# A change to a kernel

A Trainium2 kernel in raw Bass for eight cores. Each change is traced through the code before it is run; then its result is given, and at the end why.

## The inputs

From the reference program:

~~~python
D_MODEL = 2048
BATCH = 1
SEQ = 256
DEPTH = 1
DEC_BATCH = 8
DEC_SEQ = 4
PAST_LEN = 2048
PAGE_SIZE = 128
HEAD_DIM = 128
MLSTM_HEADS = 8
GDN_HEADS = 8
MLSTM_WIDTH = MLSTM_HEADS * HEAD_DIM
GDN_WIDTH = GDN_HEADS * HEAD_DIM
MIX_WIDTH = MLSTM_WIDTH + GDN_WIDTH
CONV_W = 4
N_META = 16
CHUNK = 64
D_FF = -(-8 * D_MODEL // (3 * 256)) * 256
EPS = 1e-6
IN_SIZES = (MLSTM_WIDTH,) * 4 + (MLSTM_HEADS,) * 2 + (GDN_WIDTH,) * 4 + (GDN_HEADS,) * 2
IN_COLS = sum(IN_SIZES)
kernel_name = "hymba_mlstm_gdn_decode_step"
_drawn_inputs = setup_inputs
def setup_inputs(seed: int = 0) -> dict:
    key = jax.random.key(seed)
    ks = jax.random.split(key, 32)
    f32 = jnp.float32
    nrm = lambda k, shape, s: jax.random.normal(k, shape, f32) * s
    gain = lambda k, shape: 1.0 + 0.05 * jax.random.normal(k, shape, f32)
    dt = jnp.exp(jax.random.uniform(ks[20], (DEPTH, GDN_HEADS), f32, np.log(1e-3), np.log(1e-1)))
    return {
        "x_prompt": nrm(ks[0], (BATCH, SEQ, D_MODEL), 1.0),
        "x_sample": nrm(ks[1], (DEC_BATCH, DEC_SEQ, D_MODEL), 1.0),
        "state_mlstm_C": nrm(ks[2], (DEPTH, DEC_BATCH, MLSTM_HEADS, HEAD_DIM, HEAD_DIM), 0.1),
        "state_mlstm_n": nrm(ks[3], (DEPTH, DEC_BATCH, MLSTM_HEADS, HEAD_DIM), 0.5),
        "state_mlstm_m": 2.0 + nrm(ks[4], (DEPTH, DEC_BATCH, MLSTM_HEADS), 1.0),
        "state_gdn_S": nrm(ks[5], (DEPTH, DEC_BATCH, GDN_HEADS, HEAD_DIM, HEAD_DIM), 0.05),
        "state_gdn_conv": nrm(ks[6], (DEPTH, DEC_BATCH, CONV_W - 1, 3 * GDN_WIDTH), 0.5),
        "meta_tokens": nrm(ks[7], (N_META, D_MODEL), 1.0),
        "norm_pre_mix": gain(ks[8], (DEPTH, D_MODEL)),
        "norm_post_mix": gain(ks[9], (DEPTH, D_MODEL)),
        "norm_pre_ffn": gain(ks[10], (DEPTH, D_MODEL)),
        "norm_post_ffn": gain(ks[11], (DEPTH, D_MODEL)),
        "w_in": nrm(ks[12], (DEPTH, D_MODEL, IN_COLS), D_MODEL ** -0.5),
        "mlstm_b_i": nrm(ks[13], (DEPTH, MLSTM_HEADS), 0.1),
        "mlstm_b_f": 3.0 + nrm(ks[14], (DEPTH, MLSTM_HEADS), 0.5),
        "mlstm_norm": gain(ks[15], (DEPTH, MLSTM_HEADS, HEAD_DIM)),
        "gdn_conv_w": nrm(ks[16], (DEPTH, CONV_W, 3 * GDN_WIDTH), CONV_W ** -0.5),
        "gdn_A_log": jnp.log(jax.random.uniform(ks[17], (DEPTH, GDN_HEADS), f32, 1.0, 16.0)),
        "gdn_dt_bias": jnp.log(jnp.expm1(dt)),
        "gdn_norm": gain(ks[18], (DEPTH, GDN_HEADS, HEAD_DIM)),
        "w_out": nrm(ks[19], (DEPTH, MIX_WIDTH, D_MODEL), MIX_WIDTH ** -0.5),
        "w_gate_up": nrm(ks[21], (DEPTH, D_MODEL, 2 * D_FF), D_MODEL ** -0.5),
        "w_down": nrm(ks[22], (DEPTH, D_FF, D_MODEL), D_FF ** -0.5),
    }
def setup_inputs(seed=0):
    import zlib
    import numpy as np
    out = dict(_drawn_inputs(seed))
    spreads = {}
    factors = {}
    for name, (base, spread) in spreads.items():
        noise = np.random.default_rng([zlib.crc32(name.encode()), seed]).standard_normal(out[name].shape)
        drawn = base * np.exp(spread * noise) if base else spread * noise
        out[name] = __import__('jax').numpy.asarray(drawn.astype(out[name].dtype))
    for name, factor in factors.items():
        out[name] = (out[name] * factor).astype(out[name].dtype)
    return out
~~~

## The kernel

This version passes the check below. Parts that the changes do not touch are left out, as marked.

~~~python
from contextlib import ExitStack
import numpy as np
import concourse.bass as bass
from concourse import mybir
F32 = mybir.dt.float32
F32R = mybir.dt.float32r
U8 = mybir.dt.uint8
ALU = mybir.AluOpType
ACT = mybir.ActivationFunctionType
CORES = 8
P = 128
D = 2048
KT = D // P
H = 8
DEC = 4
META, SEQ = 16, 256
NP = META + SEQ
OWN_P = SEQ // CORES
OWN = OWN_P + DEC
TAPS = 4
HALO = TAPS - 1
TU = NP + DEC
FRONT = 16
T = FRONT + TU
TP = 3 * P
OWN0 = T - OWN
HQ = HALO + OWN
LO = 64
# ... lines 29 to 34 left out
SMALL = 6
# ... lines 36 to 41 left out
CNS = CN + P
TRO = 300
STAGE_W = HALO + NP + HALO + DEC
SAMPLE_AT = HALO + NP + HALO
YW = STAGE_W - HALO
# ... lines 47 to 53 stand in the diff
    return [(0, 0, P), (1, P, P)] + ([(2, 2 * P, OWN if s <= 2 else OWN_P)] if s < OWN_P else [])
def width(lv):
    return sum(n for _, _, n in extents(lv))
def constant_tables():
    j = np.arange(P)
    pos = np.arange(TP)
    sample = pos >= T - DEC
    cols = {"ident": np.eye(P), "ones": np.ones((P, P)), "mean": np.full((P, P), 1.0 / P)}
    cols["ident3"] = np.concatenate([np.eye(P)[:, :n] for _, _, n in TILE], 1)
# ... lines 63 to 68 left out
    cols["cap_strict"] = np.concatenate([cap(t, np.arange(s, s + n), True) for t, s, n in TILE], 1)
    cols["cap_own"] = np.concatenate([cap(t, own, False) for t, _, _ in TILE], 1)
    group = np.where(j < OWN_P, 0, np.where(j < OWN, 1, 2))
    cols["group"] = np.stack([group == g for g in range(2)], 1) * 1.0
    cols["sel"] = ((j[:, None] % LO) == np.arange(HQ)[None, :]) * 1.0
    cols["sel_own"] = ((j[:, None] % HQ) == np.arange(HQ)[None, :]) * 1.0
    at, out, n = {}, [], 0
    for k, v in cols.items():
# ... lines 77 to 92 left out
    tile_start = start.copy()
# ... lines 94 to 97 left out
def valid_rows(core):
    v = np.ones((H, TU), np.float32)
# ... lines 100 to 103 left out
class Steps:
    def __init__(self, sem, names):
        self.sem, self.names, self.done = sem, names.split(), 0
    def at(self, it, name):
        return it * len(self.names) + self.names.index(name) + 1
    def step(self, name):
        assert self.names[self.done % len(self.names)] == name, (name, self.names[self.done % len(self.names)])
        self.done += 1
        return self.sem, 1
def need(eng, *steps):
    for c, it, name in steps:
        if it >= 0:
            eng.wait_ge(c.sem, c.at(it, name))
# ... lines 117 to 137 left out
    where, before, last = [], [], [-1] * early
# ... lines 139 to 155 left out
RAW_AT, RAW_BEFORE = places(RAW_SLOTS, LATE_RAW, (MIX_AT,) + STATES_AT)
RAW_USE = [RAW_AT[:u + 1].count(RAW_AT[u]) for u in range(UNITS)]
HI_AHEAD = HI_SLOTS
HI_COUNT = {u: u + 1 for u in range(UNITS)}
HI_AT = {u: u % HI_SLOTS for u in range(UNITS)}
# ... lines 161 to 167 stand in the diff
LAST_ROUND = [x + (x + 1) // 2 if isinstance(x, int) else x for x in ROUND]
ROUNDS = [FIRST_ROUND] + [ROUND] * (H - 2) + [LAST_ROUND]
def parts_before(order):
    n, found = 0, {}
    for x in order:
        if isinstance(x, int):
            n += x
        else:
            found[x] = n
# ... lines 177 to 183 stand in the diff
        def sem(name):
            return ctx.enter_context(nc.semaphore(name))
        raw_w = ExitStack()
        raw = [sb(f"raw{i}", [P, 2048], F32, raw_w) for i in range(RAW_SLOTS)]
        raw_w.close()
        wlo = [sb(f"wlo{i}", [P, 2048], F32R) for i in range(RAW_SLOTS)]
        whi = [sb(f"whi{i}", [P, 2048], F32R) for i in range(HI_SLOTS)]
        proj = ExitStack()
        u_hl = sb("u_hl", [P, KT, 2, TU], F32R, proj)
        proj.close()
        late_w = ExitStack()
        raw += [sb(f"raw{RAW_SLOTS + i}", [P, 2048], F32, late_w) for i in range(LATE_RAW)]
        late_w.close()
        wlo += [sb(f"wlo{RAW_SLOTS + i}", [P, 2048], F32R, late_w) for i in range(LATE_RAW)]
        x_own = sb("x_own", [P, KT, OWN], F32, late_w)
        late_w.close()
        ctx.enter_context(nc.sbuf_tensor("u_room", [P, max(2 * KT * TU, LATE_RAW * 2048 + KT * OWN)], F32))
        u_own = sb("u_own", [P, KT, 2, HQ], F32R)
        sel_r = sb("sel_r", [2 * HQ, HQ])
        wg = ExitStack()
        wg_raw = sb("wg_raw", [P, KT, 4 * H], F32, wg)
        wg_hi, wg_lo = sb("wg_hi", [P, KT, 4 * H], F32R, wg), sb("wg_lo", [P, KT, 4 * H], F32R, wg)
        wg.close()
# ... lines 207 to 209 left out
        norms = sb("norms", [P, 4 * KT + 2 * H])
        eps_c = sb("eps_c", [P, 2])
        convw = sb("convw", [P, TAPS * 3 * H])
        conv_in = sb("conv_in", [P, 3, H, HALO])
        conv_out = sb("conv_out", [P, 3, H, 2 * HALO])
        s_ctx = ExitStack()
        states = sb("states", [P, H, CNS], F32, s_ctx)
        p_states = sb("p_states", [P, H, CNS], F32, s_ctx)
        s_ctx.close()
        raw_states = [sb(f"raw_states{i}", [P, 2048], F32, s_ctx) for i in range(len(STATES_AT))]
        s_ctx.close()
        wlo_states = [sb(f"wlo_states{i}", [P, 2048], F32R, s_ctx) for i in range(len(STATES_AT))]
        s_ctx.close()
        ctx.enter_context(nc.sbuf_tensor("states_room", [P, 2 * H * CNS], F32))
        r_all, r_ffn = sb("r_all", [P, TU]), sb("r_ffn", [P, 1])
        cols = sb("cols", [P, 3, GATE_COLS, H])
        colg = sb("colg", [P, 4, H])
        rows_b = sb("rows_b", [H, B_W])
        m_out = sb("m_out", [H, 2])
        def C(name, rows=P):
            a, b = CONST_AT[name]
            return cst[0:rows, a:b]
        ident, ones, mean = C("ident"), C("ones"), C("mean")
        m_ctx = ExitStack()
# ... lines 234 to 245 left out
        late_m = ExitStack()
        l_ = lambda name, shape, dt=F32: sb(name, shape, dt, late_m)
        kn, qn, qeg = l_("kn", [P, TP]), l_("qn", [P, OWN]), l_("qeg", [P, OWN])
        dec, dec_own = l_("dec", [P, T]), l_("dec_own", [P, OWN])
        nat, pb, tinv, uinv = (l_(n, [P, TP]) for n in ("nat", "pb", "tinv", "uinv"))
# ... lines 251 to 257 stand in the diff
        qi, den, h_sum = l_("qi", [P, DEC]), l_("den", [P, 1]), l_("h_sum", [P, 1])
        hm, hsq, m_mix = l_("hm", [P, P]), l_("hsq", [P, P]), l_("m_mix", [P, OWN])
        late_m.close()
        row_ctx = ExitStack()
        r_ = lambda name, shape, dt=F32: sb(name, shape, dt, row_ctx)
        yf, li = r_("yf", [H, 3, T]), r_("li", [H, T])
        la_ctx = ExitStack()
        la = sb("la", [H, 3, T], F32, la_ctx)
        la_ctx.close()
        b_row, m_row, g_row = (r_(n, [H, T]) for n in ("b_row", "m_row", "g_row"))
        beta = r_("beta", [H, 2, T])
        gates = r_("gates", [4 * H, TU])
        col_src = r_("col_src", [H, GATE_COLS, TP])
        row_ctx.close()
        m_ctx.close()
        x_ctx = ExitStack()
        x_t = sb("x_t", [P, KT, TU], F32, x_ctx)
        x_ctx.close()
        f_ctx = ExitStack()
        f_ = lambda name, shape, dt=F32: sb(name, shape, dt, f_ctx)
        y_rows = f_("y_rows", [LO + OWN, D])
        u2 = f_("u2", [P, KT, LO + OWN], F32R)
        h_st = f_("h_st", [P, 2, 4, LO + OWN], F32R)
        gu_rows = f_("gu_rows", [LO + OWN, 2, 512])
        x1, zw, zsq = f_("x1", [P, KT, OWN]), f_("zw", [P, KT, OWN]), f_("zsq", [P, KT, OWN])
        zr, sums, sums2 = f_("zr", [P, OWN]), f_("sums", [P, 2, OWN]), f_("sums2", [P, LO + OWN])
        fe, fa, fh = f_("fe", [P, 4, OWN]), f_("fa", [P, 4, OWN]), f_("fh", [P, 4, OWN])
        extra_w = ExitStack()
        raw.append(sb(f"raw{len(raw)}", [P, 2048], F32, extra_w))
        extra_w.close()
        wlo.append(sb(f"wlo{len(wlo)}", [P, 2048], F32R, f_ctx))
        f_ctx.close()
        raw += raw_states
        wlo += wlo_states
        ctx.enter_context(nc.sbuf_tensor("m_room", [P, 10400], F32))
        row_c = sb("row_c", [H, 2, T])
        valid = sb("valid", [H, 2, TU])
        bias8 = sb("bias8", [H, 4])
        mp = sb("mp", [H, 1])
        m8 = sb("m8", [H, 1])
        a_neg = sb("a_neg", [H, 1])
        psum = ctx.enter_context(nc.psum_tensor("psum", [P, 8, 512], F32))
        raw_in = [sem(f"raw_in{i}") for i in range(RAW_PLACES)]
        last_in = [sem(f"last_in{i}") for i in range(LAST_PARTS)]
        hi_done, lo_done, unit_done = sem("hi_done"), sem("lo_done"), sem("unit_done")
# ... lines 303 to 308 stand in the diff
        a_dve = Steps(sem("a_dve"), "xn0 xn1 xn2 xn3 ulo wgl gates selr z0 z1 z2 z3 li0 li1 yf0 yf1 yf2 an lf lb sp lfv lgv bsc gsc c t8 mx ng msc rown it wlp wls ngg kh0 kh1 kh2 kh3"
                      + " gb gown egi nb bc mo cols cg0 cg1 cg2 cg3")
        a_pe = Steps(sem("a_pe"), "gates ss sel cols")
        ev = Steps(sem("ev"), "t tqq tqs tqz tqm")
        kv = Steps(sem("kv"), "gk gv mk mv")
        n_pe = Steps(sem("n_pe"), "tq")
        n_pool = Steps(sem("n_pool"), "padq pad save saveq samp sampq")
        n_conv = Steps(sem("n_conv"), " ".join(f"c{c}{i}" for c in "kqv" for i in range(1, TAPS)))
        n_dve = Steps(sem("n_dve"), "kp ks qp qs vp vs")
        n_act = Steps(sem("n_act"), "q0 k0 k1 k2 k3 esq v0 v1 v2 v3")
# ... lines 319 to 325 stand in the diff
        m_act = Steps(sem("m_act"), "exp kw0 kw1 kw2 kw3 v01 v2 absd h hsq ln rs hr cp mixhi")
        m_dve = Steps(sem("m_dve"), "e0 e1 e2 pm qi dmax drec cn mix mixlo")
        o_act = Steps(sem("o_act"), "rows0 rows2 sq0 sq1 ln r uhia uhib sqx ln2 r2")
        o_dve = Steps(sem("o_dve"), "rows1 rows3 suma zwa sumb zwb zra xa uwa zrb xb uloa uwb ulob sum2 sum3")
        o_bank = Steps(sem("o_bank"), "b0 b1 b2")
        o_pe = Steps(sem("o_pe"), "sel0 sel1 sel2 sel3 ss ss2")
        f_act = Steps(sem("f_act"), "g e l s hi")
        f_dve = Steps(sem("f_dve"), "u a h lo")
        f_pe = Steps(sem("f_pe"), "sel")
        e_act = Steps(sem("e_act"), "rows0 rows2 sq0 sq1 ln r")
        e_dve = Steps(sem("e_dve"), "rows1 rows3 suma zwa sumb zwb zra ya zrb yb")
        e_pe = Steps(sem("e_pe"), "sel0 sel1 sel2 sel3 ss")
# ... lines 338 to 377 left out
        weights8 = lambda n: norms[:, n * KT:n * KT + KT].rearrange("p (b k) -> p b k", b=2).unsqueeze(3).to_broadcast([P, 2, 8, OWN])
        each_tile = lambda t: t[:, :].unsqueeze(1).to_broadcast([P, KT, OWN])
        spread = lambda t, n: t.unsqueeze(1).to_broadcast([P, n, OWN])
# ... lines 381 to 383 left out
        def _(sp):
            for q in range(4):
                sp.dma_start(x_t[:, 4 * q:4 * q + 4, :], A["x_t"][:, 4 * q:4 * q + 4, :]).then_inc(x_in[q], 16)
            sp.dma_start(wg_raw[:, :, :], A["w_gates"]).then_inc(gates_in, 16)
            for u in range(UNITS):
                if u == 5:
                    sp.dma_start(states[:, :, :], A["states"]).then_inc(states_in, 16)
                if u == MIX_AT:
                    sp.wait_ge(ffn_pads, 1)
                if u in STATES_AT:
                    sp.wait_ge(states_out, 16 * 2 * H)
                if RAW_BEFORE[u] >= 0:
                    sp.wait_ge(unit_done, RAW_BEFORE[u] + 1)
                if u < U_OUT:
                    src = A["w_in"][u]
                elif u < U_FF:
                    src = A["w_out"][OUT_ORDER[u - U_OUT]]
                else:
                    kind, g, i = FF_ORDER[u - U_FF]
                    src = A["w_gate_up"][8 * g + i] if kind == "gu" else A["w_down"][4 * g + i]
                for n, (a, b) in enumerate(parts_of(u)):
                    sp.dma_start(raw[RAW_AT[u]][:, a:b], src[:, a:b]).then_inc(arrival(u, n)[0], 16)
                if u == 1:
                    for dst, name in ((convw, "convw"), (conv_in, "conv_in"), (row_c, "scan"),
                                      (valid, "valid"), (bias8, "bias8"), (mp, "m_in")):
                        src = A[name]
                        sp.dma_start(dst[tuple(slice(None) for _ in src.shape)], src).then_inc(small_in, 16)
                if RAW_BEFORE[u] == U_OUT - 1 > RAW_BEFORE[u - 1]:
                    sp.dma_start(x_own[:, :, :], A["x_own"]).then_inc(x_own_in, 16)
                if u == 4:
                    sp.dma_start(joins[:, :, :], A["joins"]).then_inc(joins_in, 16)
            for n, name in enumerate("ab"):
                need(sp, (e_dve, 0, "y" + name))
                sp.dma_start(O["y_t"][:, 8 * n:8 * n + 8, :], zw[:, 8 * n:8 * n + 8, :]).then_inc(y_stored, 16)
            sp.wait_ge(stored, 16 * 2)
            sp.wait_ge(y_stored, 16 * 2)
        @block.gpsimd
        def _(pool):
            pool.memset(eps_c[:, 0:1], EPS)
            pool.memset(eps_c[:, 1:2], 1.0).then_inc(*a_pool.step("eps"))
            for q in (0, 1):
                need(pool, (a_dve, 0, f"xn{q}"))
                pool.tensor_tensor(four(x_t, q), four(x_t, q), four(x_t, q), ALU.mult).then_inc(*a_pool.step(f"sq{q}"))
            need(pool, (a_pe, 0, "ss"))
# ... lines 428 to 433 left out
            def cached_rows(h):
                need(pool, (n_conv, h - 1, "cv3"))
                pool.wait_ge(small_in, 16 * SMALL)
# ... lines 437 to 439 left out
                need(pool, (kv, h, "gv"))
                pool.tensor_copy(conv_out[:, 1:3, h, 0:HALO], stage[:, :, NP:NP + HALO]).then_inc(*n_pool.step("save"))
                pool.tensor_copy(conv_out[:, 0, h, 0:HALO], stage_q[:, OWN_P:OWN_P + HALO]).then_inc(*n_pool.step("saveq"))
                pool.tensor_copy(conv_out[:, 1:3, h, HALO:], stage[:, :, STAGE_W - HALO:STAGE_W]).then_inc(*n_pool.step("samp"))
                pool.tensor_copy(conv_out[:, 0, h, HALO:], stage_q[:, HQ:HQ + HALO]).then_inc(*n_pool.step("sampq"))
# ... lines 445 to 455 stand in the diff
            pool.memset(v_tok[:, :, P:CN], 1.0)
            pool.memset(pb[:, :], 0.0)
            identities(0)
            pool.dma_start(O["m"], m_out[:, :]).then_inc(stored, 16)
            for h in range(H):
# ... lines 461 to 466 stand in the diff
            need(pool, (g_dve, H - 1, "mixlo"), (m_dve, H - 1, "mixlo"), (g_act, H - 1, "mixhi"), (m_act, H - 1, "mixhi"))
            store_states(H - 1)
            pool.memset(u2[:, :, OWN:LO].bitcast(F32), 0.0)
            pool.memset(sums2[:, OWN:LO], 0.0)
            pool.memset(h_st[:, :, :, OWN:LO].bitcast(F32), 0.0).then_inc(ffn_pads, 1)
            need(pool, (n_pool, H - 1, "sampq"))
            pool.dma_start(O["conv"], conv_out[:, :, :, :]).then_inc(stored, 16)
        @block.scalar
        def _(act):
            act.add_instruction(mybir.InstLoadActFuncSet(name=nc.get_next_instruction_name(), act_func_set_id=EXP_LN_SET,
                                                         engine=mybir.EngineType.Activation))
            act.dma_start(norms[:, :], A["norms"]).then_inc(norms_in, 16)
            act.dma_start(cst[:, :], A["table"]).then_inc(const_in, 16)
# ... lines 480 to 487 left out
            a = runner(a_act, 0)
            act.wait_ge(norms_in, 16)
            for q in range(4):
# ... lines 491 to 493 left out
                ins.then_inc(*a_act.step(f"uh{q}"))
            a("uo", u_own[:, :, 0, :], u_hl[:, :, 0, TU - HQ:TU].bitcast(F32), ACT.Copy)
            act.wait_ge(gates_in, 16)
            a("wgh", wg_hi[:, :, :], wg_raw[:, :, :], ACT.Copy, dep=False)
            for q in (2, 3):
                a(f"sq{q}", four(x_t, q), four(x_t, q), ACT.Square, (a_dve, 0, f"xn{q}"), dep=False)
# ... lines 500 to 502 left out
            a("ln", r_all[:, :], psum[:, 3, 0:TU], ACT.Ln, (a_pe, 0, "ss"), scale=1.0 / KT, bias=eps)
# ... lines 504 to 509 left out
            def own_columns(h):
# ... lines 511 to 515 left out
                need(act, (g_dve, h - 2, "gate"), (m_dve, h - 2, "qi"), (m_pe, h - 2, "num"))
                s("tqz", zo[:, h % 2, :, :], t[:, 1::2, HALO:HQ], ACT.Copy, dep=False)
                s("tqm", qm[:, h % 2, :], t[:, 2, HALO:HQ], ACT.Copy, dep=False, scale=QS)
            def first_tap(h, c):
# ... lines 520 to 527 left out
                act.wait_ge(small_in, 16 * SMALL)
# ... lines 529 to 536 left out
            def squares_kq(h):
                runner(n_act, h)("esq", sq[:, :], cs[:, 0, :], ACT.Square, (n_dve, h, "qs"), (g_dve, h - 1, "qn"))
            act.wait_ge(small_in, 16 * SMALL)
            a("ea", a_neg[:, :], bias8[:, 3:4], ACT.Exp, dep=False)
            split_hi(act, 5)
            a("abs", la[:, :, FRONT:T], yf[:, :, FRONT:T], ACT.Abs, (a_dve, 0, "yf2"))
            a("exp", la[:, :, FRONT:T], la[:, :, FRONT:T], ACT.Exp, scale=-1.0)
            a("ln1", la[:, :, FRONT:T], la[:, :, FRONT:T], ACT.Ln, bias=eps_c[0:H, 1:2])
            a("bexp", beta[:, 0, :], yf[:, 2, :], ACT.Exp, (a_dve, 0, "lb"))
            split_hi(act, 6)
            own_rows(0)
            a("iexp", rows_b[:, B_IN:B_W], rows_b[:, B_IN:B_W], ACT.Exp, (a_dve, 0, "it"))
            a("em", col_src[:, 6, OWN0:T], m_row[:, OWN0:T], ACT.Exp, (a_dve, 0, "msc"), scale=-1.0)
            a("eg", beta[:, 1, :], g_row[:, :], ACT.Exp, (a_dve, 0, "gsc"))
            a("end", rows_b[:, B_E:B_E + 1], g_row[:, 2 * P - 1:2 * P], ACT.Exp)
            a("wl", col_src[:, 1, 0:T], col_src[:, 1, 0:T], ACT.Exp, (a_dve, 0, "wls"))
            split_hi(act, 7)
            a("kh", col_src[:, 5, 0:T], col_src[:, 5, 0:T], ACT.Exp, (a_dve, 0, "kh3"))
# ... lines 555 to 580 left out
            for h in range(H):
# ... lines 582 to 584 left out
                b4, b5, b6, b7 = (psum[:, n, :] for n in range(4, 8))
# ... lines 586 to 687 left out
            e("ln", zr[:, :], psum[:, 2, 0:OWN], ACT.Ln, (e_pe, 0, "ss"), scale=1.0 / KT, bias=eps)
            e("r", zr[:, :], zr[:, :], ACT.Exp, scale=-0.5)
        @block.tensor
        def _(pe):
            def mm(out, a, b, start=True, stop=True):
                return pe.matmul(out, a, b, start=start, stop=stop, skip_group_check=True)
# ... lines 694 to 701 left out
            def squares(q):
                need(pe, (a_pool if q < 2 else a_act, 0, f"sq{q}"))
                for k in range(4 * q, 4 * q + 4):
                    ins = mm(psum[:, 3, 0:TU], mean, x_t[:, k, :], k == 0, k == KT - 1)
# ... lines 706 to 708 left out
            need(pe, (a_dve, 0, "wgl"))
            for k in range(KT):
                if k % 4 == 0:
                    need(pe, (a_dve, 0, f"xn{k // 4}"))
                ins = all_tokens(psum[0:4 * H, 7, 0:TU], wg_hi[:, k, :], wg_lo[:, k, :], k, k == 0, k == KT - 1)
            ins.then_inc(*a_pe.step("gates"))
            squares(3).then_inc(*a_pe.step("ss"))
            def unit_part(h, part):
# ... lines 717 to 720 left out
                if i in T_UNITS:
                    if i == T0 and at == 0:
                        need(pe, (ev, h - 1, "tqm"), (a_dve, 0, "ulo"))
# ... lines 724 to 733 left out
                for k in (2 * at, 2 * at + 1):
                    ins = all_tokens(psum[:, bank, 0:TU], w_hi(n, k * P, k * P + P), w_lo(n, k * P, k * P + P), k, k == 0, k == KT - 1)
                if at == 7:
                    ins.then_inc(unit_done, 1)
            def transpose_own(h):
                need(pe, (ev, h, "t"), (a_dve, 0, "selr"))
# ... lines 740 to 742 left out
            def out_part(x, bank):
# ... lines 744 to 747 left out
                need(pe, (g_dve, h, "mixlo"), (m_dve, h, "mixlo"), (kv, H - 1, "mv"), (ev, H - 1, "tqm"), (a_pool, 0, "once"))
# ... lines 749 to 755 left out
            need(pe, (a_dve, 0, "gates"))
            for q in range(4):
                ins = mm(psum[0:H, 3 + q, 0:TU], ident[0:4 * H, q * H:q * H + H], gates[:, :])
# ... lines 759 to 763 left out
            def token_columns():
                need(pe, (a_dve, 0, "bc"), (a_act, 0, "kh"))
                for t in range(3):
                    for q in range(GATE_COLS):
                        c0 = (t * GATE_COLS + q) * H
                        ins = mm(psum[:, 7, c0:c0 + H], col_src[:, q, t * P:t * P + P], ident[0:H, 0:H])
                ins.then_inc(*a_pe.step("cols"))
            def round_steps(h):
                b4, b5, b6, b7 = (psum[:, n, :] for n in range(4, 8))
                PT, UT = 0, T // 2
                tile = lambda t: slice(t * P, t * P + P)
                tokens = lambda t: slice(t * P, t * P + TILE[t][2])
                S_in = states[:, h, CN:CNS]
# ... lines 777 to 786 stand in the diff
                        mm(b4[0:n, s0:s0 + n], kn[:, tokens(t)], kn[:, s0:s0 + n])
                    mm(b4[0:OWN, T:T + OWN], kn[:, tokens(2)], qn[:, :]).then_inc(*g_pe.step("kk"))
                def trv():
                    need(pe, (n_dve, h, "vs"), (g_act, h, "kh3"))
                    for t, s0, n in TILE:
# ... lines 792 to 798 stand in the diff
                def p(lv):
                    def go():
                        need(pe, (g_dve, h, f"t{lv - 1}"))
                        if lv == LEVELS - 1:
                            for _, s0, n in extents(lv):
                                m = s0 + n // 2
                                ins = mm(b4[n // 2:n, s0 // 2:m - s0 // 2], nat[0:n // 2, m:s0 + n], tinv[0:n // 2, s0:m])
                            ins.then_inc(*g_pe.step(f"p{lv}"))
                            return
                        for t, s0, n in extents(lv):
                            ins = mm(b4[0:n, s0 // 2:(s0 + n) // 2], nat[0:n, s0:s0 + n], halves(tinv, lv, 0, s0, n)[0:n])
                        ins.then_inc(*g_pe.step(f"p{lv}"))
                    return go
                def q(lv):
                    def go():
                        need(pe, (g_dve, h, f"p{lv}"), (g_dve, h, f"u{lv - 1}"), (g_dve, h - 1, "sp"))
                        if lv == LEVELS - 1:
                            for _, s0, n in extents(lv):
                                m = s0 + n // 2
                                ins = mm(b6[0:n // 2, UT + s0 // 2:UT + m - s0 // 2], pb[n // 2:n, s0:m], uinv[n // 2:n, m:s0 + n])
                            ins.then_inc(*g_pe.step(f"q{lv}"))
                            return
                        for t, s0, n in extents(lv):
                            ins = mm(b6[0:n, PT + s0 // 2:PT + (s0 + n) // 2], uinv[0:n, s0:s0 + n], halves(pb, lv, 0, s0, n)[0:n])
                        for t, s0, n in extents(lv) if lv >= DVE_LEVELS else ():
                            ins = mm(b6[:, UT + s0 // 2:UT + (s0 + n) // 2], pb[:, tile(t)], halves(uinv, lv, 1, s0, n))
                        ins.then_inc(*g_pe.step(f"q{lv}"))
                    return go
                def w0():
                    need(pe, (g_act, h, "vb2"), (g_dve, h, f"u{LEVELS - 1}"))
                    mm(b5[:, 0:P], uinv[:, 0:P], vb_tok[:, 0, :]).then_inc(*g_pe.step("w0"))
                def s1():
                    need(pe, (g_act, h, "w0"))
                    mm(b6[:, 0:P], kh_tok[:, 0, :], wv[:, 0, :]).then_inc(*g_pe.step("s1"))
                def x1():
                    need(pe, (g_act, h, "s1"))
                    mm(b4[:, 0:P], kn[:, P:2 * P], chunk[:, 0, :]).then_inc(*g_pe.step("x1"))
                def w1():
                    need(pe, (g_dve, h, "x1"))
                    mm(b5[:, P:2 * P], uinv[:, P:2 * P], vb_tok[:, 1, :]).then_inc(*g_pe.step("w1"))
                def s2():
                    need(pe, (g_act, h, "w1"))
                    mm(b6[:, P:2 * P], kh_tok[:, 1, :], wv[:, 1, :]).then_inc(*g_pe.step("s2"))
                def x2():
                    need(pe, (g_dve, h, "s2"))
                    pe.wait_ge(states_in, 16)
                    mm(b4[0:OWN_P, 0:P], kn[:, OWN0:OWN0 + OWN_P], chunk[:, 1, :])
                    mm(b4[OWN_P:OWN, 0:P], kn[:, OWN0 + OWN_P:T], S_in).then_inc(*g_pe.step("x2"))
                def w2():
                    need(pe, (g_dve, h, "x2"))
                    mm(b5[0:OWN, 2 * P:3 * P], uinv[0:OWN, 2 * P:T], vb_tok[0:OWN, 2, :]).then_inc(*g_pe.step("w2"))
                def o():
                    need(pe, (g_act, h, "w2"))
                    a = P + OWN
                    mm(b4[:, a:a + OWN], wv[0:OWN, 2, :], dec_own[0:OWN, :], True, False)
                    mm(b4[:, a:a + OWN_P], chunk[:, 1, :], qeg[:, 0:OWN_P], False, False)
                    mm(b4[:, a + OWN_P:a + OWN], S_in, qeg[:, OWN_P:OWN], False, True).then_inc(*g_pe.step("o"))
                def st():
                    mm(b6[:, 2 * P:3 * P], kh_tok[0:OWN, 2, :], wv[0:OWN, 2, :])
                    mm(b6[:, 3 * P:4 * P], kh_tok[0:OWN, 3, :], wv[0:OWN, 2, :]).then_inc(*g_pe.step("st"))
                def ms():
                    need(pe, (g_act, h, "osq"))
                    mm(b4[:, P + 2 * OWN:P + 3 * OWN], mean, osq[:, :]).then_inc(*g_pe.step("ms"))
                def m_trk():
                    need(pe, (kv, h, "mk"), (m_dve, h - 1, "mix"), (a_dve, 0, "cols"))
                    for t, s0, n in TILE:
                        ins = pe.transpose(b7[0:n, tile(t)], km[:, s0:s0 + n], ident)
                    ins.then_inc(*m_pe.step("trk"))
                def m_sc():
# ... lines 868 to 871 left out
                def m_trv():
                    need(pe, (kv, h, "mv"), (m_act, h, "kw3"))
                    for t, s0, n in TILE:
                        ins = pe.transpose(b7[0:n, tile(t)], vm[:, s0:s0 + n], ident)
                    ins.then_inc(*m_pe.step("trv"))
                def m_num():
                    need(pe, (m_act, h, "v2"), (m_dve, h, "qi"))
# ... lines 879 to 882 left out
                def m_st():
                    need(pe, (m_act, h, "h"))
                    for t, _, n in TILE:
                        mm(b7[:, 0:CN], kw[0:n, t, :], v_tok[0:n, t, :], t == 0, t == 2)
                    mm(b7[:, CN:2 * CN], kw[0:OWN, 3, :], v_tok[0:OWN, 2, :]).then_inc(*m_pe.step("st"))
# ... lines 888 to 894 stand in the diff
                return steps
            for h in range(H):
                last = h == H - 1
                steps, part = round_steps(h), 0
                for x in ROUNDS[h]:
                    if not isinstance(x, int):
                        steps[x]()
# ... lines 902 to 910 left out
            def to_channels(n, bank, counter, act_rows, dve_rows):
                need(pe, (dve_rows if n % 2 else act_rows, 0, f"rows{n}"))
                for k in range(4 * n, 4 * n + 4):
                    ins = mm(psum[:, bank + k // 8, (k % 8) * OWN:(k % 8) * OWN + OWN], y_rows[:, k * P:k * P + P], C("sel", LO + OWN)[:, 0:OWN])
                ins.then_inc(*counter.step(f"sel{n}"))
            def mean_square(bank, counter, dve_steps):
# ... lines 917 to 919 left out
                ins.then_inc(*counter.step("ss"))
# ... lines 921 to 929 left out
            def hidden(g):
                need(pe, (f_act, g, "g"), (f_dve, g, "u"), (f_dve, g - 1, "h"))
                for half in range(2):
                    for j in range(4):
                        ins = mm(psum[:, 2 + half, j * OWN:j * OWN + OWN], gu_rows[:, half, j * P:j * P + P], C("sel", LO + OWN)[:, 0:OWN])
                ins.then_inc(*f_pe.step("sel"))
            for i, (kind, g, j) in enumerate(FF_ORDER):
                u = U_FF + i
                pe.wait_ge(*lo_of(u))
                if kind == "gu":
# ... lines 940 to 943 left out
                    for kk in range(2):
                        k = 2 * j + kk
                        for half in range(2):
                            ins = own_tokens(half, u2[:, k, :], OWN, u, 1024 * kk + 512 * half, k == 0, k == KT - 1)
# ... lines 948 to 966 left out
        def _(dve):
            copy, tt, ts, stt = dve.tensor_copy, dve.tensor_tensor, dve.tensor_scalar, dve.scalar_tensor_tensor
# ... lines 969 to 974 left out
            a = runner(a_dve, 0)
            dve.memset(psum[:, 6:8, :], 0.0)
            dve.wait_ge(norms_in, 16)
            for q in range(4):
                dve.wait_ge(x_in[q], 16)
                need(dve, (a_act, 0, f"uh{q}"))
                for k in range(4 * q, 4 * q + 4):
                    ins = stt(u_hl[:, k, 1, :], x_t[:, k, :], norms[:, k:k + 1], u_hl[:, k, 0, :].bitcast(F32), ALU.mult, ALU.subtract)
                ins.then_inc(*a_dve.step(f"xn{q}"))
# ... lines 984 to 989 left out
            dve.wait_ge(small_in, 16 * SMALL)
# ... lines 991 to 1027 left out
            a("lfv", tt, yf[:, 0, F], yf[:, 0, F], valid[:, 0, :], ALU.mult)
            a("lgv", stt, yf[:, 1, F], yf[:, 1, F], a_neg[:, 0:1], valid[:, 0, :], ALU.mult, ALU.mult)
            a("bsc", dve.tensor_tensor_scan, b_row[:, :], row_c[:, 0, :], yf[:, 0, :], 0.0, ALU.mult, ALU.add)
            a("gsc", dve.tensor_tensor_scan, g_row[:, :], row_c[:, 1, :], yf[:, 1, :], 0.0, ALU.mult, ALU.add)
            a("c", tt, col_src[:, 0, 0:T], li[:, :], b_row[:, :], ALU.subtract)
            take(0, GK)
            s0 = slice(T - DEC, T - DEC + 1)
            a("t8", tt, m8[:, :], yf[:, 0, s0], mp[:, :], ALU.add)
            a("mx", tt, li[:, s0], li[:, s0], m8[:, :], ALU.max)
            a("ng", dve.memset, yf[:, 0, s0], NEG)
            a("msc", dve.tensor_tensor_scan, m_row[:, :], yf[:, 0, :], li[:, :], 0.0, ALU.add, ALU.max)
            r_at = lambda n: rows_b[:, B_R + n:B_R + n + 1]
            a("rown", tt, rows_b[:, B_R:B_IN], b_row[:, OWN0:T], m_row[:, OWN0:T], ALU.subtract)
            a("it", ts, rows_b[:, B_IN:B_W], rows_b[:, B_R + OWN_P:B_R + OWN], mp[:, 0:1], None, ALU.add)
            split_lo(dve, 6)
            a("wlp", ts, col_src[:, 1, 0:T - DEC], col_src[:, 0, 0:T - DEC], r_at(OWN_P - 1), None, ALU.add)
            a("wls", ts, col_src[:, 1, T - DEC:T], col_src[:, 0, T - DEC:T], r_at(OWN - 1), None, ALU.add)
            a("ngg", ts, col_src[:, 2, 0:T], g_row[:, :], -1.0, None, ALU.mult)
            for n, (x, z) in enumerate(((0, P), (P, 2 * P), (2 * P, T - DEC), (T - DEC, T))):
                a(f"kh{n}", ts, col_src[:, 5, x:z], g_row[:, x:z], -1.0, g_row[:, z - 1:z], ALU.mult, ALU.add)
            a("gb", tt, rows_b[:, B_GB:B_G], g_row[:, :], yf[:, 2, :], ALU.add)
            a("gown", copy, rows_b[:, B_G:B_EG], g_row[:, OWN0:T])
            take(0, GV)
            need(dve, (a_act, 0, "eg"))
            a("egi", copy, rows_b[:, B_EG:B_E], beta[:, 1, OWN0:T])
            a("nb", stt, col_src[:, 3, 0:T], beta[:, 0, :], -1.0, beta[:, 1, :], ALU.mult, ALU.mult)
            a("bc", copy, col_src[:, 4, 0:T], beta[:, 0, :])
            a("mo", copy, m_out[:, :], m_row[:, END_P:T:END_S - END_P])
            def convolve(h, c, taps):
# ... lines 1057 to 1063 left out
                for i in taps:
                    at = (i * 3 + ch) * H + h
                    s(f"c{c}{i}", stt, dst, src[:, i:i + n], convw[:, at:at + 1], dst, ALU.mult, ALU.add)
            def silu(h, c):
                s = runner(n_dve, h)
                need(dve, (n_act, h, c + "3"))
                if c == "v":
                    need(dve, (g_pe, h - 1, "trv"))
# ... lines 1072 to 1110 left out
                        todo.pop(0)[1]()
                return go
            for h in range(H):
                go, before = filling(h), parts_before(ROUNDS[h])
                b4, b5, b6, b7 = (psum[:, n, :] for n in (4, 5, 6, 7))
# ... lines 1116 to 1122 stand in the diff
                    need(dve, (a_pe, 0, "cols"))
                    a("cols", copy, cols[:, :, :, :].rearrange("p t q h -> p (t q h)"), psum[:, 7, 0:3 * GATE_COLS * H])
# ... lines 1125 to 1134 stand in the diff
                g("kn", tt, kn[:, 0:T], cs[:, 0, 0:T], sq[:, 0:T], ALU.mult, dep=False)
                g("qn", stt, qn[:, :], cs[:, 0, T:T + OWN], QS, sq[:, T:T + OWN], ALU.mult, ALU.mult, dep=False)
                g("qeg", tt, qeg[:, :], qn[:, :], kept(K_EG), ALU.mult)
                go(before["kk"])
                need(dve, (g_pe, h, "kk"), (g_act, h, "deco"))
                g("nat", stt, nat[:, 0:T], b4[:, 0:T], -1.0, dec[:, :], ALU.mult, ALU.mult, dep=False)
                g("qkd", tt, dec_own[:, :], dec_own[:, :], b4[:, T:T + OWN], ALU.mult, dep=False)
                def join(lv):
                    w = width(lv) // 2
                    if lv == 0:
                        g("u0", dve.copy_predicated, halves(uinv, 0, 1, 0, 2 * w), blocks(joins[:, LEVELS, 0:w], 0), halves(nat, 0, 1, 0, 2 * w))
                        g("t0", dve.transpose, tinv[:, 0:SQUARES], uinv[:, 0:SQUARES])
# ... lines 1147 to 1155 left out
                for t in range(3):
                    m(f"e{t}", stt, sc_e[:, t, :], kept(K_R), col(t, 0), cap_own(t), ALU.add, ALU.min, dep=False)
                def meet(lv):
                    w = width(lv)
                    need(dve, (g_pe, h, f"p{lv}"), (g_pool, 0, "ui"))
                    g(f"p{lv}", copy, halves(pb, lv, 0, 0, w), blocks(b4[:, 0:w // 2], lv), dep=False)
                    go(before[f"q{lv}"])
                    need(dve, (g_pe, h, f"q{lv}"))
# ... lines 1164 to 1168 left out
                m("qi", tt, qi[:, :], qm[:, h % 2, OWN_P:OWN], kept(K_IN, DEC), ALU.mult, dep=False)
                meet(4)
                need(dve, (g_act, h, "z3"))
                g("gate", tt, g_gate[:, :], zo[:, h % 2, 0, :], gates_zo[:, 0, :], ALU.mult, dep=False)
                for lv in (5, 6):
                    meet(lv)
                go(before["w0"])
                need(dve, (m_act, h, "absd"))
                m("dmax", tt, den[0:OWN, :], den[0:OWN, :], col(2, 6, OWN), ALU.max, dep=False)
                m("drec", dve.reciprocal, den[0:OWN, :], den[0:OWN, :])
                go(before["x1"])
                need(dve, (g_pe, h, "x1"), (g_act, h, "vb2"))
                g("x1", stt, vb_tok[:, 1, :], b4[:, 0:P], col(1, 3), vb_tok[:, 1, :], ALU.mult, ALU.add, dep=False)
                go(before["s2"])
                need(dve, (g_pe, h, "s2"), (g_act, h, "s1"))
                g("s2", stt, chunk[:, 1, :], chunk[:, 0, :], kept(K_E, 1), b6[:, P:2 * P], ALU.mult, ALU.add, dep=False)
                go(before["x2"])
                need(dve, (g_pe, h, "x2"))
                g("x2", stt, vb_tok[0:OWN, 2, :], b4[0:OWN, 0:P], col(2, 3, OWN), vb_tok[0:OWN, 2, :], ALU.mult, ALU.add, dep=False)
                go(before["st"])
                dve.wait_ge(states_in, 16)
                need(dve, (g_pe, h, "st"))
                g("ss", stt, states[:, h, CN:CNS], states[:, h, CN:CNS], kept(K_EG + OWN - 1, 1), b6[:, 3 * P:4 * P], ALU.mult, ALU.add, dep=False)
                g("sp", stt, p_states[:, h, CN:CNS], chunk[:, 1, :], kept(K_EG + OWN_P - 1, 1), b6[:, 2 * P:3 * P], ALU.mult, ALU.add, dep=False)
                need(dve, (m_pe, h, "st"), (m_act, h, "cp"))
                m("cn", stt, states[:, h, 0:CN], states[:, h, 0:CN], kept(K_IN + DEC - 1, 1), b7[:, CN:2 * CN], ALU.mult, ALU.add, dep=False)
                go(before["ms"])
                need(dve, (g_act, h, "ors"))
                g("omul", stt, g_mix[:, :], b4[:, P + OWN:P + 2 * OWN], norms[:, 4 * KT + H + h:4 * KT + H + h + 1], osq[:, :], ALU.mult, ALU.mult, dep=False)
                g("omix", tt, g_mix[:, :], g_mix[:, :], g_gate[:, :], ALU.mult)
                need(dve, (m_pe, h, "tro"))
                m("mix", stt, m_mix[:, :], b7[:, TRO:TRO + OWN], norms[:, 4 * KT + h:4 * KT + h + 1], gates_zo[:, 1, :], ALU.mult, ALU.mult, dep=False)
                go(before["m_tro"] + 4)
                need(dve, (g_act, h, "mixhi"))
# ... lines 1203 to 1208 left out
            def sum_squares(s, name, out, squares):
                s(name, dve.tensor_reduce, out, squares.rearrange("p k t -> p t k"), mybir.AxisListType.X, ALU.add, dep=False)
            half_bank = lambda b: psum[:, b, 0:8 * OWN].rearrange("p (k t) -> p k t", k=8)
            half_weights = lambda n, h: norms[:, n * KT + 8 * h:n * KT + 8 * h + 8].unsqueeze(2).to_broadcast([P, 8, OWN])
            half_tile = lambda t: t[:, :].unsqueeze(1).to_broadcast([P, 8, OWN])
            def squares_and_weights(s, steps, bank, weights):
                for n, name in enumerate("ab"):
                    need(dve, (steps, 0, f"sq{n}"))
# ... lines 1217 to 1265 left out
            for n in (1, 3):
                dve.wait_ge(unit_done, UNITS + n)
                e(f"rows{n}", copy, y_rows[:, 512 * n:512 * n + 512], psum[0:LO + OWN, 4 + n, :], dep=False)
            squares_and_weights(e, e_act, 0, 3)
            need(dve, (e_act, 0, "r"))
            for n, name in enumerate("ab"):
                e("zr" + name, tt, half(zw, n), half(zw, n), half_tile(zr), ALU.mult, dep=False)
                e("y" + name, tt, half(zw, n), half(zw, n), half(x1, n), ALU.add)
# ... lines 1274 to 1276 left out
def lay_out(inputs):
# ... lines 1278 to 1307 left out
    for core in range(CORES):
        n = META + OWN_P * (core + 1)
        x = np.zeros((TU, D), np.float32)
# ... lines 1311 to 1315 left out
        own = {"x_t": x_t, "x_own": x_t[:, :, TU - OWN:], "states": states, "valid": valid_rows(core),
# ... lines 1317 to 1320 left out
def put_together(results):
    y = [r["y_t"].transpose(1, 0, 2).reshape(D, OWN).T for r in results]
    C = lambda s: s[:, :, 0:P].transpose(1, 0, 2)
    n = lambda s: s[:, :, P].T
    S = lambda s: s[:, :, CN:].transpose(1, 0, 2)
# ... lines 1326 to 1329 left out
    return (np.ascontiguousarray(np.concatenate([a[:OWN_P] for a in y])[None]), np.ascontiguousarray(np.stack([a[OWN_P:] for a in y])),
            one(C(last["p_states"])), one(n(last["p_states"])), one(last["m"][:, 0]), one(S(last["p_states"])), one(conv(last["conv"][..., :HALO])),
            each(lambda r: C(r["states"])), each(lambda r: n(r["states"])), each(lambda r: r["m"][:, 1]),
            each(lambda r: S(r["states"])), each(lambda r: conv(r["conv"][..., HALO:])))
def kernel(**inputs):
    import concourse.bacc as bacc
    from concourse.bass_utils import run_bass_kernel_spmd
    nc = bacc.Bacc("TRN2", target_bir_lowering=False, num_devices=CORES)
# ... lines 1338 to 1343 stand in the diff
~~~

## The check

Each version is built for the chip and then run in the instruction-level simulator with its race detector on. The run must end, and the outputs must be finite and agree with the reference within bounds. A version can fail by a data race, a semaphore race, a deadlock, NaN or inf, wrong values, a read of memory that it has not written, or a refusal by the build. The simulator fills memory that was never written with NaN and refuses most reads of bytes that still belong to an earlier tile.

## Change 1, to the kernel above

~~~diff
--- before.py
+++ after.py
@@ -47,7 +47,7 @@
 Y_SAMPLE = NP + HALO
 B_GB, B_G, B_EG, B_E, B_R, B_IN = 0, T, T + OWN, T + 2 * OWN, T + 2 * OWN + 1, T + 3 * OWN + 1
 B_W = B_IN + DEC
-K_G, K_EG, K_E, K_R, K_IN = (x - B_G for x in (B_G, B_EG, B_E, B_R, B_IN))
+K_G, K_EG, K_E, K_R, K_IN = B_G, B_EG, B_E, B_R, B_IN
 GATE_COLS = 7
 def extents(lv):
     s = 1 << lv
@@ -161,7 +161,7 @@
 HI_BEFORE = {u: u - HI_SLOTS if u >= HI_SLOTS else -1 for u in range(UNITS)}
 LO_COUNT = HI_COUNT
 OUT_TURN = {u - U_OUT: max(0, 4 * (HI_BEFORE[u] - U_OUT) + 4) for u in range(U_OUT + 3, U_FF + HI_SLOTS - 2)}
-ROUND = ["bc", "ss", 2, "kk", "trk", 2, "p1", 1, "q1", 2, "p2", 1, "q2", 3, "p3", 1, "q3", "trv", "m_trk", "m_sc", 2,
+ROUND = ["ss", 2, "kk", "trk", 2, "p1", 1, "q1", 2, "p2", 1, "q2", 3, "p3", 1, "q3", "trv", "m_trk", "m_sc", 2,
          "p4", 1, "q4", 3, "p5", 1, "q5", "m_trv", 2, "p6", 1, "q6", "m_num", 2,
          "w0", 1, "s1", 1, "x1", 2, "w1", 1, "s2", 1, "x2", 2, "w2", 1, "o", "st", "m_st", 2, "ms", "m_tro", 99]
 FIRST_ROUND = ["cols"] + ROUND
@@ -177,7 +177,7 @@
     return found
 def names_in(order, m):
     return " ".join(x[2:] if m else x for x in order if isinstance(x, str) and x.startswith("m_") == m)
-def build_layer(nc, A, O):
+def build_layer(nc, A, O, rows_d):
     with ExitStack() as ctx:
         def sb(name, shape, dt=F32, c=ctx):
             return c.enter_context(nc.sbuf_tensor(name, shape, dt))
@@ -251,7 +251,7 @@
         kh_tok = l_("kh_tok", [P, 4, P])
         vb_tok, wv = l_("vb_tok", [P, 3, P]), l_("wv", [P, 3, P])
         chunk = l_("chunk", [P, 2, P])
-        bct = l_("bct", [P, B_W - B_G])
+        bcast = l_("bcast", [P, 2, B_W])
         osq, g_mix, gates_zo, g_gate = l_("osq", [P, OWN]), l_("g_mix", [P, OWN]), l_("gates_zo", [P, 2, OWN]), l_("g_gate", [P, OWN])
         sc_e, sc_p = l_("sc_e", [P, 3, OWN]), l_("sc_p", [P, 3, OWN])
         kw, v_tok = l_("kw", [P, 4, P]), l_("v_tok", [P, 3, CN])
@@ -303,6 +303,7 @@
         x_in = [sem(f"x_in{i}") for i in range(4)]
         norms_in, const_in, small_in, joins_in, gates_in, states_in, x_own_in = (sem(n) for n in (
             "norms_in", "const_in", "small_in", "joins_in", "gates_in", "states_in", "x_own_in"))
+        rows_out, rows_in = sem("rows_out"), [sem(f"rows_in{i}") for i in range(2)]
         stored, states_out, y_stored, ffn_pads = sem("stored"), sem("states_out"), sem("y_stored"), sem("ffn_pads")
         a_pool = Steps(sem("a_pool"), "eps sq0 sq1 once zst zcs pads")
         a_act = Steps(sem("a_act"), "uh0 uh1 uh2 uh3 uo wgh sq2 sq3 ln r ea abs exp ln1 bexp iexp em eg end wl kh")
@@ -319,7 +320,7 @@
         lvs = range(1, LEVELS)
         g_pe = Steps(sem("g_pe"), names_in(ROUND, False))
         g_act = Steps(sem("g_act"), "ln rs decx deco z1 z2 z3 kh0 kh1 kh2 kh3 vb0 vb1 vb2 w0 s1 w1 w2 osq oln ors mixhi")
-        g_dve = Steps(sem("g_dve"), "bct e0 e1 e2 eo kn qn qeg nat qkd u0 t0 p1 t1 u1 p2 t2 u2 p3 t3 u3 p4 t4 u4 gate p5 t5 u5 p6 u6"
+        g_dve = Steps(sem("g_dve"), "e0 e1 e2 eo kn qn qeg nat qkd u0 t0 p1 t1 u1 p2 t2 u2 p3 t3 u3 p4 t4 u4 gate p5 t5 u5 p6 u6"
                       " x1 s2 x2 ss sp omul omix mixlo")
         g_pool = Steps(sem("g_pool"), "ui")
         m_pe = Steps(sem("m_pe"), names_in(ROUND, True))
@@ -445,11 +446,19 @@
             def identities(h):
                 need(pool, (g_pe, h - 1, "w2"))
                 pool.tensor_tensor(uinv[:, 0:T], C("ident3"), C("ident3"), ALU.mult).then_inc(*g_pool.step("ui"))
+            def broadcast_rows(h):
+                need(pool, (g_dve, h - 2, "sp"), (m_dve, h - 2, "cn"))
+                pool.dma_start(bcast[:, h % 2, :], rows_d[h:h + 1, :].to_broadcast([P, B_W])).then_inc(rows_in[h % 2], 16)
             def store_states(h):
                 need(pool, (g_dve, h, "sp"), (m_dve, h, "cn"))
                 pool.dma_start(O["states"][:, h, :], states[:, h, :]).then_inc(states_out, 16)
                 pool.dma_start(O["p_states"][:, h, :], p_states[:, h, :]).then_inc(states_out, 16)
             cached_rows(0)
+            need(pool, (a_dve, 0, "egi"), (a_act, 0, "wl"))
+            pool.dma_start(rows_d, rows_b[:, :]).then_inc(rows_out, 16)
+            pool.wait_ge(rows_out, 16)
+            for h in range(2):
+                broadcast_rows(h)
             need(pool, (a_dve, 0, "cols"))
             for buf in (kn, nat, tinv, uinv):
                 pool.memset(buf[:, T:TP], 0.0)
@@ -461,6 +470,8 @@
                 last_rows(h)
                 if h:
                     store_states(h - 1)
+                    if h + 1 < H:
+                        broadcast_rows(h + 1)
                 if h + 1 < H:
                     cached_rows(h + 1)
                     identities(h + 1)
@@ -777,10 +788,6 @@
                 def ss():
                     need(pe, (n_act, h, "esq"), (g_dve, h - 1, "omul"), (a_dve, 0, "cols"))
                     mm(b4[:, 0:T + OWN], ones, sq[:, :]).then_inc(*g_pe.step("ss"))
-                def bc():
-                    need(pe, (g_act, h - 1, "w2"), (a_dve, 0, "egi"), (a_act, 0, "kh"))
-                    pe.wait_ge(small_in, 16 * SMALL)
-                    mm(b5[:, 0:B_W], ident[0:H, h:h + 1].to_broadcast([H, P]), rows_b[:, :]).then_inc(*g_pe.step("bc"))
                 def kk():
                     need(pe, (g_dve, h, "qn"))
                     for t, s0, n in TILE:
@@ -792,7 +799,7 @@
                         ins = pe.transpose(b5[0:n, tile(t)], cs[:, 1, s0:s0 + n], ident)
                     ins.then_inc(*g_pe.step("trv"))
                 def trk():
-                    need(pe, (g_dve, h, "kn"), (g_dve, h, "eo"))
+                    need(pe, (g_dve, h, "kn"), (g_act, h - 1, "w2"))
                     for t, s0, n in TILE:
                         ins = pe.transpose(b5[0:n, tile(t)], kn[:, s0:s0 + n], ident)
                     ins.then_inc(*g_pe.step("trk"))
@@ -888,7 +895,7 @@
                 def m_tro():
                     need(pe, (m_dve, h, "cn"), (m_act, h, "hr"))
                     pe.transpose(b7[:, TRO:TRO + OWN], hm[0:OWN, :], ident[0:OWN, 0:OWN]).then_inc(*m_pe.step("tro"))
-                steps = dict(cols=token_columns, ss=ss, bc=bc, kk=kk, trv=trv, trk=trk, w0=w0, s1=s1, x1=x1, w1=w1, s2=s2, x2=x2, w2=w2, o=o, st=st, ms=ms,
+                steps = dict(cols=token_columns, ss=ss, kk=kk, trv=trv, trk=trk, w0=w0, s1=s1, x1=x1, w1=w1, s2=s2, x2=x2, w2=w2, o=o, st=st, ms=ms,
                              m_trk=m_trk, m_sc=m_sc, m_trv=m_trv, m_num=m_num, m_st=m_st, m_tro=m_tro)
                 for lv in lvs:
                     steps[f"p{lv}"], steps[f"q{lv}"] = p(lv), q(lv)
@@ -1116,7 +1123,7 @@
                 g, m = runner(g_dve, h), runner(m_dve, h)
                 PT, UT = 0, T // 2
                 col = lambda t, q, rows=P: cols[0:rows, t, q, h:h + 1]
-                kept = lambda k, n=OWN: bct[:, k:k + n]
+                kept = lambda k, n=OWN: bcast[:, h % 2, k:k + n]
                 cap_own = lambda t: C("cap_own")[:, t * OWN:t * OWN + OWN]
                 group = lambda n: C("group", OWN)[:, n:n + 1]
                 if h == 0:
@@ -1125,10 +1132,10 @@
                     need(dve, (a_dve, 0, "cols"))
                     for n in range(4):
                         a(f"cg{n}", ts, colg[0:OWN, n, :], cols[0:OWN, 2, 5 if n < 2 else 1, :], C("group", OWN)[:, n % 2:n % 2 + 1], None, ALU.mult, dep=False)
-                need(dve, (g_pe, h, "bc"))
-                g("bct", copy, bct[:, :], b5[:, B_G:B_W], dep=False)
+                dve.wait_ge(rows_in[h % 2], 16 * (h // 2 + 1))
+                need(dve, (g_pe, h - 1, "o"))
                 for t, s0, n in TILE:
-                    g(f"e{t}", stt, dec[:, s0:s0 + n], b5[:, s0:s0 + n], col(t, 2), C("cap_strict")[:, s0:s0 + n], ALU.add, ALU.min, dep=False)
+                    g(f"e{t}", stt, dec[:, s0:s0 + n], kept(B_GB + s0, n), col(t, 2), C("cap_strict")[:, s0:s0 + n], ALU.add, ALU.min, dep=False)
                 g("eo", stt, dec_own[:, :], kept(K_G), col(2, 2), cap_own(2), ALU.add, ALU.min)
                 go(before["ss"])
                 need(dve, (g_act, h, "rs"), (g_pool, h, "ui"))
@@ -1338,6 +1345,7 @@
     maps = lay_out(inputs)
     A = {name: nc.dram_tensor(f"in_{name}", a.shape, mybir.dt.from_np(a.dtype), kind="ExternalInput").ap() for name, a in maps[0].items()}
     O = {name: nc.dram_tensor(f"out_{name}", shape, F32, kind="ExternalOutput").ap() for name, shape in OUTPUTS.items()}
-    build_layer(nc, A, O)
+    rows_d = nc.dram_tensor("gate_rows", (H, B_W), F32).ap()
+    build_layer(nc, A, O, rows_d)
     r = run_bass_kernel_spmd(nc, [{f"in_{k}": v for k, v in m.items()} for m in maps], core_ids=list(range(CORES)))
     return put_together([{name: core[f"out_{name}"] for name in OUTPUTS} for core in r.results])
~~~

### Trace

1. The diff, in order.
 - K_ constants: offsets become absolute, B_G=292 and so on.
 - ROUND: "bc" is dropped from the PE order.
 - `build_layer` gains `rows_d`.
 - `bct` [P,113] becomes `bcast` [P,2,405] in `late_m`.
 - New semaphores: `rows_out` and `rows_in[0..1]`.
 - g_dve: step "bct" is dropped.
 - Pool: new `broadcast_rows`, a DMA of `rows_b` to DRAM, two broadcasts ahead of the `cols` wait, then one per head.
 - PE: `bc()` (bank 5) is removed; `trk` now waits for w2 of h-1.
 - DVE: `kept` reads `bcast[:, h % 2]`; the b5 copy goes; new waits on `rows_in` and on g_pe "o".
 - Host: DRAM tensor "gate_rows" (H, B_W).

2. Sizes. TU=276, T=292, OWN=36, OWN0=256, TP=384. B_EG=328, B_E=364, B_R=365, B_IN=401, B_W=405. `kept(B_GB + s0, n)` covers 0..291, `kept(K_G)` 292..327, `kept(K_EG)` 328..363, `kept(K_E, 1)` 364, `kept(K_R)` 365..400, `kept(K_IN, DEC)` 401..404. All lie within 405, and each holds the row the old offsets named, since `bct` began at B_G. The indices agree.

3. Are `rows_b` values complete before the DRAM store? Pool runs `need(pool, (a_dve, 0, "egi"), (a_act, 0, "wl"))`. The DVE writers gb, gown, egi, rown and it come at or before egi in the step list. The ACT writers iexp and end come before wl. All 405 columns of 8 rows are written. The semaphore counts cover them.

4. Does the broadcast read DRAM before the store lands? The Trainium skill's DMA page says two DMAs on one queue are not ordered and the full semaphore increment is what counts. `pool.wait_ge(rows_out, 16)` sits between store and broadcasts, and only one DMA uses that semaphore. Closed.

5. `rows_in` counts. h=0: wait `rows_in[0]`>=16. h=1: `rows_in[1]`>=16. h=4: `rows_in[0]`>=48. h=7: `rows_in[1]`>=64, from broadcasts 1, 3, 5, 7. Can the increment for h+2 meet the wait for h? Broadcast h+2 is issued after `(g_dve, h, "sp")`, which follows DVE's wait for h. One DMA is in flight per semaphore, so no semaphore race.

6. Slot reuse. Readers of `kept`: e0..e2, eo, qeg, the m "e" steps, qi, s2, ss, sp, cn, all on DVE. Broadcast h waits for sp and cn of h-2, the last in each counter. At pool trip h=1, `broadcast_rows(2)` waits for sp 0 and cn 0, which `store_states(0)` has already waited for. At h=6 it issues head 7; at h=7 none. Steady state is sound.

7. Waits removed with `bc`: w2 of h-1 guarded bank 5. `trk` is now the next bank 5 writer printed and carries `(g_act, h - 1, "w2")`. Its old wait on "eo" covered DVE reads of b5, which no longer exist. `dec_own` is overwritten by eo while PE step "o" of h-1 reads it; the new `need(dve, (g_pe, h - 1, "o"))` covers that. Bank 5 and `dec_own` are covered.

8. Is `bcast` free memory for the first two broadcasts? `late_m.close()` is followed by `row_ctx`, so the row tensors are laid from the same start. Offsets within `late_m`, in floats: kn 0..384, qn to 420, qeg to 456, dec to 748, dec_own to 784, nat/pb/tinv/uinv to 2320, kh_tok to 2832, vb_tok to 3216, wv to 3600, chunk to 3856. `bcast` therefore takes 3856..4666: slot 0 is 3856..4261, slot 1 is 4261..4666.

9. Offsets in `row_ctx`: yf 0..876, li to 1168, `la` opened and closed over what follows, b_row to 1460, m_row to 1752, g_row to 2044, beta to 2628, gates to 2904, `col_src` [H,7,384] 2904..5592. Within it q=2 is 3672..4056, q=3 is 4056..4440, q=4 is 4440..4824. `bcast` lies wholly inside `col_src`: the tail of q=2, all of q=3 and 226 floats of q=4, on partitions 0..7, which the 128-partition DMA also writes. Small alignment padding cannot remove an overlap with about 950 floats on either side.

10. Is `col_src` still live then? After egi, DVE runs `a("nb", stt, col_src[:, 3, 0:T], ...)`, writing 4056..4348, and `a("bc", copy, col_src[:, 4, 0:T], ...)`, writing 4440..4732. PE reads all seven columns in `token_columns`, after `(a_dve, 0, "bc"), (a_act, 0, "kh")`, both later than the steps Pool waited for. Pool's `need(pool, (a_dve, 0, "cols"))`, which shows that PE has read `col_src`, stands after the loop `for h in range(2): broadcast_rows(h)`.

11. Could another wait order them? `broadcast_rows(0)` and `(1)` have needs at it=-2 and -1, which `need` skips. `rows_out` shows only the store's landing. DVE waits on `rows_in[0]` only after its "cols" copy, too late for nb and bc; PE's `token_columns` waits on neither. So the DMA write and nb, bc and the PE reads are unordered on every schedule. Had the DMA landed late the values could be right, but nothing orders the pair.

12. Other places. Space: `late_m` grows by 697 floats under `m_room` of 10400; lines 234 to 245 are left out, so the total cannot be formed. Operand legality: a DRAM source row broadcast to 128 partitions repeats the source only, which the skill's DMA page allows. Deadlock: Pool's earlier wait on egi and wl needs nothing printed that Pool issues after it, and the later `cols` wait implied the same progress.

13. Weighing: the steady-state ring, counts, offsets and bank 5 hold. The first two broadcasts write over live `col_src` before PE turns it into token columns, with no order against DVE's nb and bc or PE's reads. The race detector should report this pair before any output is compared; wrong gate columns would be the consequence behind it. The forecast is a data race in SBUF.

Verdict before the run: it fails with a data race (chance of passing: 4 in 100).

### Result

The version failed with a data race.

~~~text
RaceCondition: Single-core race (core 0)
WRITE(bcast) without proper synchronization with prior op WRITE(col_src) which is DVE instruction #67, but this WRITE is only synchronized with DVE instructions through #66. The current op is SDMA packets on SWDGE queue 0 (qPoolDynamic) engines 0,1,2,3,4,5,6,7,8,9,10,11,12,13,14,15 (#1 on engine 0).
Prior Instruction I-7709 : DVE TensorScalarPtr wait:S[a_dve]>=42 out=[dt.float32@col_src_set+1152:[[2688, 8], [1, 292]]] in=[dt.float32@beta_set:[[584, 8], [1, 292]], -1, dt.float32@beta_set+292:[[584, 8], [1, 292]]] op0=AluOpType.mult reverse0=False op1=AluOpType.mult reverse1=False apply_transpose=False is_tensor_scalar_addr=False is_scalar_tensor_tensor=True is_tensor_tensor_scan=False negate_second_output=False  update:S[a_dve]++1
Current Instruction I-514 :  PL DMACopy wait:S[rows_out]>=16 out=[dt.float32@bcast_set:[[810, 128], [1, 405]]] in=[dt.float32@gate_rows_set:[[0, 128], [1, 405]]] queue=qPoolDynamic mode=Copy oob_is_err=True cce_op=AluOpType.bypass single_packet=False ant_dge_precooked=False  update:S[rows_in0]+=16
~~~

## Trying a fix

Steps 9 to 11 found this. I-7709 writes `col_src_set+1152`, which is 3 * 384, so it is `nb`; its wait `S[a_dve]>=42` is for `egi`. I-514 is the broadcast into slot 0. Pool has waited only through `egi`, so the first broadcasts must follow Pool's wait for `cols`.

~~~diff
--- before.py
+++ after.py
@@ -458,7 +458,7 @@
             pool.dma_start(rows_d, rows_b[:, :]).then_inc(rows_out, 16)
             pool.wait_ge(rows_out, 16)
+            need(pool, (a_dve, 0, "cols"))
             for h in range(2):
                 broadcast_rows(h)
-            need(pool, (a_dve, 0, "cols"))
             for buf in (kn, nat, tinv, uinv):
                 pool.memset(buf[:, T:TP], 0.0)
~~~

DVE's `cols` follows `nb` and `bc` and waits for PE's reads of `col_src`, so waiting for it orders both first broadcasts. DVE waits for `rows_in` only after its `cols` copy, so no cycle of waits arises, and the counts stay. Later broadcasts already wait for `sp` and `cn`. The remaining risk is the 697 floats added under `m_room`, whose total rests partly on left-out lines. A pass is likely. Chance of passing: 88 in 100.

The patched version passed the check.

The run confirms that ordering both first broadcasts after `cols` removes the reported race, with no cycle of waits; the patched version was not run on a chip. The patch cures the fault and keeps the change. It gives up the overlap of those two broadcasts with `nb`, `bc` and PE's column reads; the store to `rows_d` stays early. Other printed places need no like repair. The space doubt brought no fault in this run.

## Why change 1 failed

The rule comes from the code's aliasing: tensors opened in `late_m` and in `row_ctx` lie from one base, so a first write into `late_m` must follow the last use of the row tensors under it.

Before the change that order came for free. DVE's copy into `bct` stood after its own `cols` step, which waits for PE's last read of `col_src`. A DMA issued by Pool inherits none of DVE's order, only what Pool has waited for.

A chip would be exposed too: a DMA landing before `nb` or `bc` loses broadcast values on partitions 0 to 7, and one landing between them and PE's reads spoils the gate columns. How the timing falls is not run.

The trace in hindsight. The forecast was right. Steps 8 to 11 decided it. Step 6 is false where it calls sp and cn "the last in each counter": omul, omix and mixlo follow sp, and mix and mixlo follow cn. Of the printed steps, sp and cn are the last in each counter that read `bcast`, so the ring's waits still suffice for what is printed. The recounted column bounds, 697 floats of growth and semaphore values hold. The space doubt of step 12 rested on left-out lines; the patched version keeps the layout and passed. That run also met no fault in the ring, bank 5 or `dec_own` orders of steps 5 to 7, which says nothing about a chip.

To carry over. When a buffer that was first written late gains an earlier DMA write, lay out the closed `ExitStack` regions that share its bytes and check that the DMA's waits cover the last writer and reader of every tensor under it.
